# A change to a kernel

A Trainium2 kernel in Tile for eight cores. Each change is traced through the code before it is run; then its result is given, and at the end why.

## The inputs

From the reference program:

~~~python
D_MODEL = 1024
BATCH = 1
SEQ = 512
DEPTH = 1
CTX_LEN = 256
GRID_W = 64
NORM_EPS = 1e-6
A_GROUPS = 8
A_WIDTH = 1024
A_GW = A_WIDTH // A_GROUPS
A_CHUNK = 128
B_HEADS = 8
B_HEAD_DIM = 128
B_WIDTH = B_HEADS * B_HEAD_DIM
B_CHUNK = 64
SHORT_CONV = 3
D_FF = 2816
FFN_CONV = 3
OFF_K = 0
OFF_V = OFF_K + B_WIDTH
OFF_BA = OFF_V + B_WIDTH
OFF_Q = OFF_BA + 4 * B_HEADS
OFF_Z = OFF_Q + B_WIDTH
OFF_U = OFF_Z + B_WIDTH
OFF_AV = OFF_U + A_WIDTH
OFF_GA = OFF_AV + A_WIDTH
OFF_GB = OFF_GA + D_MODEL
IN_COLS = OFF_GB + D_MODEL
STATE_COLS = OFF_Q
kernel_name = 'hybrid_gmlp_gdn_dit_block'
_first_inputs = setup_float32
_narrow_inputs = setup_float32
~~~

The reference program's inputs, by name, type and shape, before any split over the cores:

~~~text
x: bfloat16 [1, 512, 1024]
c: bfloat16 [1, 1024]
ctx: bfloat16 [1, 256, 1024]
c_ctx: bfloat16 [1024]
w_mod: bfloat16 [1, 1024, 6144]
b_mod: bfloat16 [1, 6144]
norm1_g: bfloat16 [1, 1024]
w_in: bfloat16 [1, 1024, 8224]
conv_qkv: bfloat16 [1, 3, 3072]
a_log: bfloat16 [1, 2, 8]
dt_bias: bfloat16 [1, 2, 8]
onorm_g: bfloat16 [1, 128]
w_proj_b: bfloat16 [1, 1024, 1024]
a_ln_g: bfloat16 [1, 1024]
a_ln_b: bfloat16 [1, 1024]
a_ws: bfloat16 [1, 8, 128, 128]
a_bs: bfloat16 [1, 8, 128]
w_proj_a: bfloat16 [1, 1024, 1024]
w_out: bfloat16 [1, 1024, 1024]
norm2_g: bfloat16 [1, 1024]
w_up: bfloat16 [1, 1024, 5632]
ffn_conv_w: bfloat16 [1, 3, 2816]
ffn_conv_b: bfloat16 [1, 2816]
w_down: bfloat16 [1, 2816, 1024]
final_g: bfloat16 [1024]
~~~

## The kernel

This version passes the check below. Parts that the changes do not touch are left out, as marked.

~~~python
import numpy as np
import ml_dtypes
from concourse import mybir
import concourse.bass as bass
BF = mybir.dt.bfloat16
F32 = mybir.dt.float32
I32 = mybir.dt.int32
I16 = mybir.dt.int16
ALU = mybir.AluOpType
AF = mybir.ActivationFunctionType
G8 = [list(range(8))]
EPS = 1e-6
D = 1024
NB = 1056 + 1024
OFF_K, OFF_V, OFF_BA, OFF_Q = 0, 1024, 2048, 2080
OFF_Z, OFF_U, OFF_AV, OFF_GA = 3104, 4128, 5152, 6176
A8 = ("core_a", "core_b", "hbm")
LEVELS = [1, 2, 4, 8, 16, 32, 64]
def input_shard_spec():
    return {
        "x": (None, A8, None),
        "ctx": (None, A8, None),
# ... lines 23 to 32 left out
def _const_table():
# ... lines 34 to 38 left out
    def add(name, m):
        nonlocal pos
        cols[name] = (pos, pos + m.shape[1])
        pos += m.shape[1]
        mats.append(m.astype(np.float32))
    add("id", p == f)
    add("ones", np.ones((128, 128)))
    add("tf", p <= f)
# ... lines 47 to 58 left out
def kernel(tc, ins, outs):
    nc = tc.nc
    V, S, T, P = nc.vector, nc.scalar, nc.tensor, nc.gpsimd
# ... lines 62 to 69 left out
    def bank(name, shape, dt=F32, tag="b"):
        return ps.tile(shape, dt, name=name, tag=tag, bufs={"b": 5, "f": 2, "a": 1}[tag])
    cur = [eb]
    def tile(name, shape, dt=BF, pool=None, tag=None):
        return (pool or cur[0]).tile(shape, dt, name=name, **({"tag": tag, "bufs": 1} if tag else {}))
# ... lines 75 to 77 left out
    def C(name):
        a, b = ccol[name]
        return cst[:, a:b]
# ... lines 81 to 88 left out
    def rows(eng, t, r0, ap, n=128):
        k = ap.shape[-1] // n
        eng.dma_start(out=t[r0 : r0 + k, 0:n], in_=ap.rearrange("o (k p) -> (o k) p", p=n))
# ... lines 92 to 99 left out
    rows(nc.scalar, prn, 0, ins["norm1_g"])
    S.activation(one1[:], one1[:], AF.Tanh)
    rows(P, prn, 8, b_mod[:, bass.ds(pid * 256, 256)])
    alog = tile("alog", [128, 2])
    dtb = tile("dtb", [128, 2])
    P.dma_start(out=alog[:], in_=ins["a_log"].rearrange("o d h -> o (d h)").broadcast_to([128, 2]))
    P.dma_start(out=dtb[:], in_=ins["dt_bias"].rearrange("o d h -> o (d h)").broadcast_to([128, 2]))
    cvp = tile("cvp", [3, 3, 128])
    P.dma_start(out=cvp[:], in_=ins["conv_qkv"][0].rearrange("t (w c) -> t w c", w=3)[:, :, bass.ds(pid * 128, 128)])
    nc.scalar.dma_start(out=cst[:, 256:], in_=ctab[:, 256:])
    def wslice(name, off, n=128):
        t = tile(name, [128, 8, n], tag=name)
        d = nc.sync.dma_start(out=t[:], in_=w_in[:, bass.ds(pid * n + off, n)].rearrange("(k p) f -> p k f", p=128))
        return t, d
# ... lines 114 to 130 left out
    def ld(eng, out_, in_):
        later.append(eng.dma_start(out=out_, in_=in_))
# ... lines 133 to 137 left out
    lnb = tile("lnb", [128, 128])
    ld(nc.sync, lnb[:], ins["a_ln_b"].broadcast_to([128, 128]))
    ong = tile("ong", [128, 128])
    ld(nc.sync, ong[:], ins["onorm_g"].broadcast_to([128, 128]))
    wm2 = tile("wm2", [128, 8, 512])
    ld(nc.sync, wm2[:], w_mod[:, bass.ds(pid * 512 + 2048, 512)].rearrange("(k p) f -> p k f", p=128))
# ... lines 144 to 146 left out
    ld(nc.sync, ffp[3:4, 0:352], ins["ffn_conv_b"][:, :])
    r8 = lambda ap: ap.rearrange("o (k p) -> (o k) p", p=128)
    ld(nc.sync, prb[0:8, :], r8(ins["norm2_g"]))
    ld(nc.sync, prb[8:16, :], r8(ins["final_g"].rearrange("(o d) -> o d", o=1)))
    ld(nc.sync, prb[16:20, :], r8(b_mod[:, bass.ds(pid * 512 + 2048, 512)]))
    def big(name, src, k, n, pool=None):
        t = tile(name, [128, k, n], pool=pool)
        for h in range(0, k, 2):
            later.append(nc.sync.dma_start(out=t[:, h : h + 2, :], in_=src[h * 128 : (h + 2) * 128, :].rearrange("(k p) f -> p k f", p=128)))
        return t
# ... lines 157 to 162 left out
    m2g = tile("m2g", [128, 8, 4], F32, pool=sb)
    lsg = tile("lsg", [128, 8, 8], F32, pool=sb)
    gag = [tile(f"gag{j}", [128, 8, 64], pool=sb) for j in range(2)]
    usg = tile("usg", [128, 8, 64], pool=sb)
    og = tile("og", [128, 8, 64], pool=sb)
    allout = [xg, cg, m1g, m2g, lsg, *gag, usg, og]
    ccx = [None, None]
    def open_cc(stack, tiles):
        ccx[0] = stack.enter_context(tc.collective(replica_groups=G8, shared_outs=[t[:] for t in tiles], sems=len(tiles)))
        ccx[1] = iter(ccx[0].sems)
# ... lines 173 to 175 left out
        def __init__(self, ins):
            self.ins = ins
    def gather(dst, src, pat="R p f -> S p R f", rearr=False):
        cc = ccx[0]
        sem = next(ccx[1])
        n0 = len(nc.cur_bb.bb.instructions)
        inc = cc.remote_dma_broadcast_einops(dst, src, remote_sem=sem, **{"rearrange" if rearr else "repeat": pat})
        trig = [i_ for i_ in nc.cur_bb.bb.instructions[n0:] if isinstance(i_, mybir.InstRemoteDMABroadcastHostgenTriggerAnt)][-1]
        cc.wait_inc(sem, inc, acquire=[dst])
        return Trigger(trig)
    def order(i_, j_, cls=mybir.DependencyClass.NoSync):
        tc.add_manual_dep(i_.ins, j_.ins.name, mybir.DependencyInfo(cls, mybir.DependencyReason.DATA), reason="order")
        return i_
    def nosync(i_, j_):
        return order(i_, j_)
    def sync(i_, j_):
        return order(i_, j_, mybir.DependencyClass.Sync)
    def warm(n, after):
        p = bank("warm", [128, 512], F32, "f")
        for _ in range(n):
            after = nosync(T.matmul(p[:], C("id"), cst[:, 0:512], start=True, stop=True), after)
        return after
    def rsqrt(x, shape, name):
        y = tile(name + "_y", shape, F32)
        t = tile(name + "_t", shape, F32)
        V.tensor_scalar(t[:].bitcast(I32), x.bitcast(I32), 1, None, ALU.logical_shift_right)
        V.tensor_scalar(y[:].bitcast(I32), t[:].bitcast(I32), -1, 0x5F3759DF, ALU.mult, ALU.add)
        for _ in range(2):
            V.scalar_tensor_tensor(t[:], x, -0.5, y[:], ALU.mult, ALU.mult)
            V.tensor_tensor(t[:], t[:], y[:], ALU.mult)
            V.scalar_tensor_tensor(y[:], t[:], 1.5, y[:], ALU.add, ALU.mult)
        return y
# ... lines 208 to 212 left out
    def power(x, shape, name, e, op0=None, s0=0.0):
        y = tile(name, shape, F32)
        if op0 is not None:
            P.tensor_scalar(y[:], x, s0, None, op0)
            x = y[:]
        return y, P.tensor_tensor(y[:], x, pws[e][0 : shape[0], 0:1].broadcast_to(shape), ALU.pow)
    sqj = tile("sqj", [96, D], tag="sqj")
    ssa = tile("ssa", [96, 2], F32)
# ... lines 221 to 223 left out
    yz = [(l, d) for l in range(6) for d in range(2)]
    zero = lambda l, d: P.memset(Yt[d][l][:].rearrange("p a b -> p (a b)").bitcast(I32), 0)
    for l, d in yz[:4]:
        zero_i = zero(l, d)
# ... lines 228 to 231 left out
    th = tile("cth", [128, 16], F32)
    nosync(S.activation(th[:], pT[:, 0:16], AF.Tanh, scale=0.5), sq_i)
    V.scalar_tensor_tensor(th[:], th[:], 1.0, pT[:, 0:16], ALU.add, ALU.mult)
    cT = tile("cT", [128, 8, 2], pool=sb)
    cT_i = V.tensor_scalar(cT[:].rearrange("p k v -> p v k"), th[:].rearrange("p (v k) -> p v k", v=2), 0.5, None, ALU.mult)
    ssx = tile("ssx", [96, 1], F32)
    ssx_i = nosync(V.tensor_scalar(ssx[:], ssa[:, 0:1], ssa[:, 1:2], 1.0 / D, ALU.add, ALU.mult), cT_i)
    rsx, rsx_i = power(ssx[:], [96, 1], "rsx", -0.5)
    nosync(rsx_i, zero_i)
    xn = tile("xn", [96, D], tag="xn")
    xn_i = V.tensor_scalar(xn[:, 0:512], xin[:, 0:512], rsx[:], None, ALU.mult)
    xn2_i = S.activation(xn[:, 512:1024], xin[:, 512:1024], AF.Copy, scale=rsx[:])
    m1p = bank("m1p", [128, 2, 2])
    for j in range(2):
        for k in range(8):
            m1_i = T.matmul(m1p[:, j, :], wm1[:, k, j * 128 : (j + 1) * 128], cT[:, k, :], start=k == 0, stop=k == 7)
    pnp = bank("pnp", [128, 10], BF)
    nosync(T.transpose(pnp[:], prn[:, :], cst[0:10, 0:10]), m1_i)
    pN = tile("pN", [128, 10], F32)
    nosync(V.tensor_copy(pN[:], pnp[:]), xn_i)
    n1T, b1T = pN[:, 0:8], pN[:, 8:10]
    m1s = tile("m1s", [128, 2, 2], F32)
    V.tensor_tensor(m1s[:], m1p[:], b1T.unsqueeze(2).broadcast_to([128, 2, 2]), ALU.add)
    fl = lambda t: t[:].rearrange("p a b -> p (a b)")
    fl3 = lambda t: t[:].rearrange("p r a b -> p r (a b)")
    gather(m1g[:], fl(m1s))
    cxp = bank("cxp", [128, 8, 32], BF)
# ... lines 259 to 265 left out
    A1 = tile("A1", [128, 8, 2], F32)
    V.scalar_tensor_tensor(A1[:], m1v[:, 8:16, :], 1.0, n1T.unsqueeze(2).broadcast_to([128, 8, 2]), ALU.add, ALU.mult)
    xts = tile("xts", [128, 8, 64])
    cts = tile("cts", [128, 8, 32])
    ctf = tile("ctf", [128, 8, 32], F32)
    bc = lambda ap, n: ap.broadcast_to([128, 8, n])
    V.tensor_tensor(ctf[:], cxp[:], bc(A1[:, :, 1:2], 32), ALU.mult)
    V.tensor_tensor(cts[:], ctf[:], bc(m1v[:, 0:8, 1:2], 32), ALU.add)
    gather(fl3(cg), fl(cts))
    gate = None
    for k in range(8):
        if k % 2:
            ins_ = V.tensor_scalar(xts[:, k, :], xtp[k % 2][:, k // 2, :], A1[:, k, 0:1], m1v[:, k, 0:1], ALU.mult, ALU.add)
        else:
            ins_ = S.activation(xts[:, k, :], xtp[k % 2][:, k // 2, :], AF.Identity, scale=A1[:, k, 0:1], bias=m1v[:, k, 0:1])
        pgate = ins_
    gather(fl3(xg), fl(xts))
    def pg(i_):
        tc.add_manual_dep(i_.ins, pgate.ins.name, mybir.DependencyInfo(mybir.DependencyClass.Sync, mybir.DependencyReason.DATA), reason="keep the queue free")
        return i_
    def tok_mm(outf, h, nt, w, after=None):
        for t in range(nt):
            for k in range(8):
                i_ = T.matmul(outf(t), h[:, k, 128 * t : 128 * t + 128], w[:, k, :], start=k == 0, stop=k == 7)
                if after is not None:
                    order(i_, after)
        return i_
    pe = [None]
    def pe_order(i_):
        if pe[0] is not None:
            order(i_, pe[0])
        pe[0] = i_
        return i_
    def mm(o, l, r, start, stop):
        return pe_order(T.matmul(o, l, r, start=start, stop=stop))
    def tr(o, i_):
        return pe_order(T.transpose(o, i_, C("id")))
    fills = []
    def fill(n):
        for _ in range(min(n, len(fills))):
            fills.pop(0)()
    hx = tile("hx", [128, 8, 512])
    hc = tile("hc", [128, 8, 256])
# ... lines 309 to 313 left out
    wbs = tile("wbs", [128, 8, 4])
    wbs_i = pg(P.tensor_copy(wbs[:].unsqueeze(3), wba[:].rearrange("p k (c h) -> p k c h", h=8)[:, :, :, bass.ds(pid, 1)]))
    nosync(wbs_i, hc_i)
    for l, d in yz[4:]:
        nosync(zero(l, d), wbs_i)
    for k in range(8):
        hx_i = V.tensor_copy(hx[:, k, :].rearrange("p (r f) -> p r f", r=8), xg[:, :, k, :])
# ... lines 321 to 323 left out
    def proj_c(w, h, n, tag):
        st = {}
        def go(k):
            if k == 0:
                st["p"] = bank("pj", [128, n], F32, tag)
            mm(st["p"][:].rearrange("p (r f) -> p r f", r=8), w[:, k, :], h[:, :, k, :], k == 0, k == 7)
            if k == 7:
                st["r"] = eb.tile([128, n], BF, name="cvr", tag=f"cvr{n}", bufs=2)
                st["i"] = S.activation(st["r"][:], st["p"][:], AF.Copy)
        return st, [lambda k=k: go(k) for k in range(8)]
    def conv_c(st, wi, n, dst, tag, after=None):
        s2 = {}
        def go(k):
            r = st["r"]
            if k == 0:
                s2["y"] = bank("cv", [128, n], F32, tag)
            y = s2["y"]
            if k == 0:
                mm(y[:], dg[:, 3 * wi + 1, :], r[:], True, False)
            elif k == 1:
                mm(y[:, 1:n], dg[:, 3 * wi, :], r[:, 0 : n - 1], False, False)
            else:
                mm(y[:, 0 : n - 1], dg[:, 3 * wi + 2, :], r[:, 1:n], False, True)
                u = eb.tile([128, n], BF, name="cvu", tag=f"cvu{n}", bufs=2)
                t_ = s2["t"] = S.activation(u[:], y[:], AF.Tanh, scale=0.5)
                if after is not None:
                    nosync(t_, after[0])
                s2["v"] = V.scalar_tensor_tensor(dst, u[:], 1.0, y[:], ALU.add, ALU.mult)
        return s2, [lambda k=k: go(k) for k in range(3)]
    def run(ts):
        for t_ in ts:
            t_()
    def toks(src, n, nm, tag, evac):
        st = {}
        def go(t):
            if t == 0:
                st["tp"] = bank("tp" + nm, [128, n, 128], BF, tag)
            tr(st["tp"][:, t, :], src[:, t * 128 : (t + 1) * 128])
            if t == n - 1:
                evac(st["tp"])
        return [lambda t=t: go(t) for t in range(n)]
    def proj_tm(w, tag, st):
        def go(t, k):
            if t == 0 and k == 0:
                st["p"] = bank("pt", [128, 4, 128], F32, tag)
            st["i"] = mm(st["p"][:, t, :], hx[:, k, 128 * t : 128 * t + 128], w[:, k, :], k == 0, k == 7)
        return [lambda t=t, k=k: go(t, k) for t in range(4) for k in range(8)]
    def proj_cm(w, j0, tag, done):
        st = {}
        def go(b, k):
            if b == 0 and k == 0:
                st["p"] = bank("pu", [128, 512], F32, tag)
            mm(st["p"][:, 256 * b : 256 * b + 256].rearrange("p (r f) -> p r f", r=4), w[:, k, j0 : j0 + 128], xg[:, 4 * b : 4 * b + 4, k, :], k == 0, k == 7)
            if b == 1 and k == 7:
                done(st["p"])
        return [lambda b=b, k=k: go(b, k) for b in range(2) for k in range(8)]
    kT = tile("kT", [128, 768])
    qT = tile("qT", [128, 512])
    vT = tile("vT", [128, 768])
    st_kc, t_kc = proj_c(wk, cg, 256, "b")
# ... lines 384 to 389 left out
    for i in range(9):
        i_ = V.tensor_scalar(dg[:, i, :], C("id"), cvT[:, i // 3, i % 3 : i % 3 + 1], None, ALU.mult)
        if i > 2:
            order(i_, hx_i)
    run(conv_c(st_kc, 0, 256, kT[:, 0:256], "b")[1])
    xrp = bank("xrp", [128, 8, 64], BF, "b")
    xrp_0 = None
# ... lines 397 to 407 left out
    za = tile("za", [128, 6, 2], F32)
    V.tensor_tensor(za[:], bap[:, :, 2:4], dtb[:].unsqueeze(1).broadcast_to([128, 6, 2]), ALU.add)
    zab = tile("zab", [128, 6, 2], F32)
    zab_i = V.scalar_tensor_tensor(zab[:], za[:], -1.0, za[:], ALU.mult, ALU.min)
    tb = tile("tb", [128, 6, 2], F32)
    tb_i = S.activation(tb[:], bap[:, :, 0:2], AF.Tanh, scale=0.5)
    ze_i = S.activation(zab[:], zab[:], AF.Exp)
    kcv, t_ = conv_c(st_kx, 0, 512, kT[:, 256:768], "b")
    run(t_)
    nosync(kcv["t"], ze_i)
    order(kcv["v"], zab_i)
    eal = tile("eal", [128, 2], F32)
    nosync(S.activation(eal[:], alog[:], AF.Exp), pgate)
    zln = tile("zln", [128, 6, 2], F32)
    ln_i = nosync(S.activation(zln[:], zab[:], AF.Ln, bias=1.0), kcv["t"])
    nosync(ln_i, tb_i)
    lexp_i = nosync(S.activation(one1[:], one1[:], AF.Exp), ln_i)
    sq = tile("rksq", [128, 6, 128], tag="rksq")
    order(V.tensor_tensor(sq[:].rearrange("p t f -> p (t f)"), kT[:], kT[:], ALU.mult), zab_i)
# ... lines 427 to 438 left out
    njs = tile("njs", [128, 2, 6], F32)
    V.tensor_tensor(njs[:], beta[:], rk2[:].unsqueeze(1).broadcast_to([128, 2, 6]), ALU.mult)
    kk = []
    for t0, n in ((0, 4), (4, 2)):
# ... lines 443 to 447 left out
    kkj = tile("kkj", [128, 2, 6, 128], tag="kkj")
    kj = lambda d, a, n: njs[:, d, a : a + n].unsqueeze(2).broadcast_to([128, n, 128])
    ka_i = V.tensor_tensor(kkj[:, 0, 0:4, :], kk[0][:], kj(0, 0, 4), ALU.mult)
    kb_i = V.tensor_tensor(kkj[:, 0, 4:6, :], kk[1][:], kj(0, 4, 2), ALU.mult)
    V.scalar_tensor_tensor(zln[:], za[:], 0.0, zln[:], ALU.max, ALU.add)
    g = tile("g", [128, 2, 6], F32)
    g_i = V.scalar_tensor_tensor(
        g[:].rearrange("p d t -> p t d"), zln[:], -1.0, eal[:].unsqueeze(1).broadcast_to([128, 6, 2]), ALU.mult, ALU.mult
    )
    for i_ in (ka_i, kb_i):
        nosync(i_, g_i)
    st_vc, t_vc = proj_c(wv, cg, 256, "f")
    st_vx, t_vx = proj_c(wv, xg, 512, "f")
    run(t_vc)
    gt = tile("gt", [128, 2, 6, 128], tag="gt")
    E = tile("E", [128, 2, 6, 128])
# ... lines 464 to 474 left out
    gl = tile("gl", [128, 12])
    nosync(P.tensor_copy(gh[:], gf), gtp_i)
    gl_i = P.tensor_tensor(gl[:], gf, gh[:], ALU.subtract)
    qk4 = tile("qk4", [128, 6], F32)
    nosync(P.tensor_scalar(qk4[:], kss[:], 0.25, None, ALU.mult), gl_i)
    irk, _ = power(qk4[:], [128, 6], "irk", 0.5)
    for d in range(2):
# ... lines 482 to 485 left out
        e1 = bank("e1", [128, 4, 128])
        mm(e1[:], C("id"), C("nb" if d else "nf").unsqueeze(1).broadcast_to([128, 4, 128]), True, False)
        mm(e1[:], st, gt[:, d, 2:6, :], False, True)
        e_i = S.activation(E[:, d, 2:6, :], e1[:], AF.Exp)
        if d == 0:
            run(t_av[16:24])
    for t in (4, 5):
        nosync(S.activation(kkj[:, 1, t, :], kk[1][:, t - 4, :], AF.Copy, scale=njs[:, 1, t : t + 1]), e_i)
    for i_ in (ka_i, kb_i):
        nosync(i_, gtv_i)
    order(V.tensor_tensor(kkj[:, 1, 0:4, :], kk[0][:], kj(1, 0, 4), ALU.mult), gtv_i)
    cup = bank("cup", [128, 36])
# ... lines 498 to 501 left out
    ex_i = S.activation(ex[:].rearrange("p a d t -> p (a d t)"), cup[:], AF.Exp)
    nosync(ex_i, e_i)
    MT = tile("MT", [128, 2, 6, 128])
    for d in range(2):
# ... lines 506 to 512 left out
    run(t_av[24:32])
    va = tile("va", [128, 4, 128])
    lst = tile("lst", [128, 2, 4], F32)
    for t in range(4):
        g_i = S.activation(va[:, t, :], av["p"][:, t, :], AF.Gelu_apprx_tanh, accum_out=lst[:, 0, t : t + 1])
        nosync(g_i, ex_i)
    gelu_i = [g_i]
    Ti = [tile(f"Ti{d}", [128, 6, 128]) for d in range(2)]
    Ri = [tile(f"Ri{d}", [128, 6, 128]) for d in range(2)]
    idb = C("id").unsqueeze(1).broadcast_to([128, 6, 128])
    for d in range(2):
        nosync(P.tensor_copy(Ti[d][:], idb), hc_i)
        nosync(P.tensor_copy(Ri[d][:], idb), hc_i)
    def half(ap, hi, s):
        v = ap.rearrange("p m (b h s) -> p m b h s", h=2, s=s)
        return v[:, :, :, 1 if hi else 0, :]
    def wide(ap, s):
        return ap.rearrange("p (b s) -> p b s", s=s).unsqueeze(1).broadcast_to([128, 6, 64 // s, s])
    chains = {}
    def chained(key, i_):
        if key in chains:
            order(i_, chains[key])
        chains[key] = i_
        return i_
    def first_level(d):
        tcol = half(Ti[d][:], d == 1, 1)
        yp = bank("yp", [128, 6, 64, 1])
        for m in range(6):
            mm(yp[:, m], MT[:, d, m, :], tcol[:, m], True, True)
        chained("v", V.copy_predicated(tcol, wide(C(f"{'mb' if d else 'mf'}1").bitcast(I16), 1), yp[:]))
    def first_r(d):
        rcol, msk = half(Ri[d][:], d == 0, 1), C(f"{'mf' if d else 'mb'}1")
        if d:
            return chained("v", V.copy_predicated(rcol, wide(msk.bitcast(I16), 1), half(MT[:, d], d == 0, 1)))
        r1 = tile(f"r1{d}", [128, 6, 64, 1])
        P.tensor_tensor(r1[:], half(MT[:, d], d == 0, 1), wide(msk, 1), ALU.mult)
        return P.tensor_tensor(rcol, rcol, r1[:], ALU.add)
    Ys = {}
    def step_y(d, s):
        Y = Yt[d][LEVELS.index(s) - 1]
        tcol = half(Ti[d][:], d == 1, s)
        yp = bank("yp", [128, 6, 64 // s, s])
        for m in range(6):
            mm(yp[:, m], MT[:, d, m, :], tcol[:, m], True, True)
        chained("v", V.tensor_tensor(half(Y[:], d == 1, s), yp[:], wide(C(f"{'mb' if d else 'mf'}{s}"), s), ALU.mult))
        Ys[d] = Y
    pend = {}
    def pre_z(d, s):
        if s < 64:
            tcol = half(Ti[d][:], d == 1, s)
            zp = pend["z", d] = bank("zp", [128, 6, 64 // s, s])
            if d:
                mm(zp[:], C("id"), tcol, True, False)
    def step_z(d, s):
        if s == 64:
            return
        tcol, yc = half(Ti[d][:], d == 1, s), half(Ys[d][:], d == 1, s)
        zp = pend["z", d]
        for m in range(6):
            mm(zp[:, m], Ri[d][:, m, :], yc[:, m], d == 0, d == 0 or m == 5)
        if d:
            chained("s", S.copy(tcol, zp[:]))
        else:
            chained("v", V.tensor_tensor(tcol, tcol, zp[:], ALU.add))
    def step_w(d, s):
        rcol = half(Ri[d][:], d == 0, s)
        wp = bank("wp", [128, 6, 64 // s, s])
        if d:
            mm(wp[:], C("id"), rcol, True, False)
        for m in range(6):
            mm(wp[:, m], Ys[d][:, m, :], rcol[:, m], d == 0, d == 0 or m == 5)
        if d:
            chained("s", S.copy(rcol, wp[:]))
        else:
            chained("v", V.tensor_tensor(rcol, rcol, wp[:], ALU.add))
    ktok = tile("ktok", [128, 6, 128])
    nkg = tile("nkg", [128, 2, 6, 128])
    kd = tile("kd", [128, 2, 6, 128])
    vs = tile("vs", [128, 6, 128], tag="rksq")
    qtok = tile("qtok", [128, 4, 128])
    qg = tile("qg", [128, 2, 4, 128], tag="wq")
    QK = tile("QK", [128, 2, 4, 128], tag="xn")
    QKj = tile("QKj", [128, 2, 4, 128])
    qss = tile("rqss", [128, 4], F32)
    rq2 = tile("rq2", [128, 4], F32)
    col = lambda ap, n: ap.unsqueeze(2).broadcast_to([128, n, 128])
    def ev_k(tp):
        S.copy(ktok[:], tp[:])
        for d in range(2):
            nosync(P.tensor_tensor(nkg[:, d], ktok[:], col(nex[:, d], 6), ALU.mult), r0_i)
        for d in range(2):
            P.tensor_tensor(kd[:, d], ktok[:], col(jx[:, d], 6), ALU.mult)
    def ev_v(tp):
        for t in range(6):
            S.activation(vs[:, t, :], tp[:, t, :], AF.Copy, scale=irk[:, t : t + 1])
    def ev_q(tp):
        S.copy(qtok[:], tp[:])
        for d in range(2):
            P.tensor_tensor(qg[:, d], qtok[:], col(ex[:, 0, d, 2:6], 4), ALU.mult)
    qn = {}
    def q_norm(t):
        if t == 0:
            sq = tile("rqsq", [128, 4, 128])
            V.tensor_tensor(sq[:].rearrange("p t f -> p (t f)"), qT[:], qT[:], ALU.mult)
            qn["sq"], qn["p"] = sq, bank("rqssp", [128, 4], F32, "f")
        mm(qn["p"][:, t : t + 1], qn["sq"][:, t, :], C("ones")[:, 0:1], True, True)
        if t == 3:
            V.tensor_scalar(qss[:], qn["p"][:], 4 * EPS, None, ALU.add)
            V.tensor_scalar(rq2[:], qss[:], 16384.0 * EPS, None, ALU.mult)
    def qk_mm(t):
        if t == 0:
            qn["k"] = bank("qk", [128, 4, 128], F32, "f")
        mm(qn["k"][:, t, :], kT[:, (t + 2) * 128 : (t + 3) * 128], qT[:, t * 128 : (t + 1) * 128], True, True)
    def qk_done(d, h):
        for t in (2 * h, 2 * h + 1):
            S.activation(QKj[:, d, t, :], qn["k"][:, t, :], AF.Copy, scale=js[:, d, t + 2 : t + 3])
        if h:
            P.tensor_tensor(QK[:, d], QKj[:, d], E[:, d, 2:6, :], ALU.mult)
    st_q, t_q = proj_c(wq, xg, 512, "f")
    lt = {}
    awT = tile("awT", [128, 128])
    pB = tile("pB", [128, 34], F32, pool=sb)
    sc = tile("sc", [128, 128])
    def mix_a():
        p = bank("awp", [128, 128], BF, "f")
        tr(p[:], aw[:])
        S.copy(awT[:], p[:])
    def mix_b():
        p = bank("scp", [128, 128], F32, "f")
        mm(p[:], lnb[:], awT[:], True, False)
        mm(p[:], C("ones")[0:1, :], absr[:], False, True)
        S.copy(sc[:], p[:])
    def late_a():
        p = bank("prbp", [128, 34], BF, "f")
        pe_order(T.transpose(p[:, 0:21], prb[:], cst[0:21, 0:21]))
        for j in range(3):
            pe_order(T.transpose(p[:, 22 + 4 * j : 26 + 4 * j], ffp[:, j * 128 : (j + 1) * 128], cst[0:4, 0:4]))
        S.copy(pB[:, 0:21], p[:, 0:21])
        S.copy(pB[:, 22:34], p[:, 22:34])
    zs_ = {}
    t_z = proj_tm(wz, "a", zs_)
    zz = tile("zz", [128, 4, 128])
    zt = tile("zt", [128, 4, 128])
    def z_done():
        p = zs_["p"]
        S.activation(zt[:], p[:], AF.Tanh, scale=0.5)
        for t in range(4):
            V.scalar_tensor_tensor(zz[:, t], zt[:, t], 1.0, p[:, t], ALU.add, ALU.mult)
        P.tensor_tensor(zz[:], zz[:], ong[:].unsqueeze(1).broadcast_to([128, 4, 128]), ALU.mult)
    def zf(n):
        return [t_z.pop(0) for _ in range(n)]
    fills += t_vx[4:] + t_q
    fills += toks(kT, 6, "k", "f", ev_k)
    fills += conv_c(st_vc, 1, 256, vT[:, 0:256], "f", gelu_i)[1]
    fills += zf(3)
    fills += conv_c(st_vx, 1, 512, vT[:, 256:768], "f", gelu_i)[1]
    fills += zf(2)
    fills += conv_c(st_q, 2, 512, qT[:], "f", gelu_i)[1]
    fills += zf(3)
    fills += toks(vT, 6, "v", "f", ev_v)
    fills += zf(2)
    fills += toks(qT, 4, "q", "f", ev_q)
    fills += zf(2)
    fills += [lambda t=t: q_norm(t) for t in range(4)]
    fills += [late_a] + zf(1) + [mix_a] + zf(1)
    fills += [lambda t=t: qk_mm(t) for t in range(4)] + [mix_b]
    first_level(0)
    r0_i = first_r(0)
    run(t_vx[:4])
    first_level(1)
    fill(2)
    step_y(0, 2)
    first_r(1)
    fill(2)
    step_y(1, 2)
    fill(2)
    for n_, s in enumerate(LEVELS[1:]):
        pre_z(0, s)
        pre_z(1, s)
        step_z(0, s)
        fill(1)
        step_w(0, s)
        fill(2)
        step_z(1, s)
        fill(2)
        if s < 64:
            step_y(0, 2 * s)
        fill(2)
        step_w(1, s)
        fill(1)
        if s < 64:
            step_y(1, 2 * s)
        fill(2)
        if n_ == 0:
            vsq = tile("vsq", [128, 128])
            for t in range(4):
                S.activation(vsq[:], va[:, t, :], AF.Square, accum_out=lst[:, 1, t : t + 1])
            gather(lsg[:], fl(lst))
    uT = tile("uT", [128, 512])
    gs = tile("gs", [128, 2, 512], tag="wk")
    t_u = proj_cm(wu, 0, "f", lambda p: S.activation(uT[:], p[:], AF.Gelu_apprx_tanh))
    def g_done(p, j):
        S.activation(gs[:, j, :], p[:], AF.Tanh, scale=0.5)
        gather(gag[j][:], gs[:, j, :], "R p (S f) -> S p R f", True)
    t_g = [t_ for j in range(2) for t_ in proj_cm(wg, j * 128, "f", lambda p, j=j: g_done(p, j))]
    A2 = tile("A2", [128, 8], F32, pool=sb)
    vln = tile("vln", [128, 4, 128])
    us = tile("us", [128, 4, 128])
    m2v = m2g[:].rearrange("p r j -> p (r j)")
    def late_m(j):
        if j == 0:
            lt["m"] = bank("m2p", [128, 4], F32, "a")
        for k in range(8):
            mm(lt["m"][:, j : j + 1], wm2[:, k, j * 128 : (j + 1) * 128], cT[:, k, 0:1], k == 0, k == 7)
    def late_done():
        m2s = tile("m2s", [128, 4], F32)
        V.tensor_tensor(m2s[:], lt["m"][:], pB[:, 16:20], ALU.add)
        gather(m2g[:], m2s[:])
        V.scalar_tensor_tensor(A2[:], m2v[:, 16:24], 1.0, pB[:, 0:8], ALU.add, ALU.mult)
    def ln_stats():
        lsum = tile("lsum", [128, 8], F32)
        nosync(V.tensor_reduce(lsum[:], lsg[:].rearrange("p r f -> p f r"), axis=mybir.AxisListType.X, op=ALU.add), lt['sv'])
        V.tensor_scalar(lsum[:], lsum[:], 1.0 / D, None, ALU.mult)
        lvar = tile("lvar", [128, 4], F32)
        P.tensor_tensor(lvar[:], lsum[:, 0:4], lsum[:, 0:4], ALU.mult)
        P.tensor_tensor(lvar[:], lsum[:, 4:8], lvar[:], ALU.subtract)
        lrs, _ = power(lvar[:], [128, 4], "lrs", -0.5, ALU.add, EPS)
        lt['s'], lt['r'] = lsum, lrs
    def ln_apply():
        lsum, lrs = lt['s'], lt['r']
        for t in range(4):
            nosync(V.tensor_scalar(vln[:, t, :], va[:, t, :], lsum[:, t : t + 1], lrs[:, t : t + 1], ALU.subtract, ALU.mult), lt['on'])
    def mix_c():
        p = bank("smp", [128, 4, 128], F32, "f")
        for t in range(4):
            mm(p[:, t, :], vln[:, t, :], awT[:], True, True)
        V.scalar_tensor_tensor(us[:], p[:], pB[:, 20:21], sc[:].unsqueeze(1).broadcast_to([128, 4, 128]), ALU.mult, ALU.add)
        V.tensor_tensor(us[:].rearrange("p t f -> p (t f)"), us[:].rearrange("p t f -> p (t f)"), uT[:], ALU.mult)
        gather(usg[:], us[:].rearrange("p t f -> p (t f)"), "R p (S f) -> S p R f", True)
    WU = tile("WU", [128, 2, 6, 256])
    AT = tile("AT", [128, 2, 6, 128], tag="gt")
    GT = tile("GT", [128, 2, 4, 128], tag="sqj")
    St = tile("St", [128, 2, 6, 128], tag="kkj")
    orders = ([0, 1, 2, 3, 4, 5], [1, 0, 5, 4, 3, 2])
    def wu_part(i, n=0):
        for d in range(2):
            fill(n * d)
            m0 = min(orders[d][i], orders[d][i + 1])
            wu_p = bank("wup", [128, 2, 256])
            for e in range(2):
                mm(wu_p[:, e, 0:128], Ri[d][:, m0 + e, :], nkg[:, d, m0 + e, :], True, True)
                mm(wu_p[:, e, 128:256], Ri[d][:, m0 + e, :], vs[:, m0 + e, :], True, True)
            (S.copy if d else V.tensor_copy)(WU[:, d, m0 : m0 + 2, :], wu_p[:])
    def at_part(i, n=0):
        for d in range(2):
            fill(n * d)
            m = orders[d][i]
            ap_ = bank("atp", [128, 128])
            mm(ap_[:], WU[:, d, m, 0:128], kd[:, d, m, :], True, True)
            V.scalar_tensor_tensor(AT[:, d, m, :], C("id"), ex[:, 2, d, m : m + 1], ap_[:], ALU.mult, ALU.add)
    def st_part(i):
        for d in range(2):
            m = orders[d][i]
            sp = bank("sp", [128, 128])
            mm(sp[:], kd[:, d, m, :], WU[:, d, m, 128:256], True, i == 0)
            if i > 0:
                mm(sp[:], AT[:, d, m, :], St[:, d, m, :], False, True)
            nxt = orders[d][i + 1]
            if d:
                S.copy(St[:, d, nxt, :], sp[:])
            else:
                lt["sv"] = V.tensor_copy(St[:, d, nxt, :], sp[:])
    def gt_part(i):
        for d in range(2):
            m = orders[d][i]
            gp = bank("gtp", [128, 128])
            mm(gp[:], qg[:, d, m - 2, :], C("id"), True, False)
            mm(gp[:], WU[:, d, m, 0:128], QK[:, d, m - 2, :], False, True)
            S.copy(GT[:, d, m - 2, :], gp[:])
    so = tile("so", [128, 4], F32)
    osq = tile("osq", [128, 2, 128])
    on = tile("on", [128, 4, 128])
    ops = {}
    def out_part(t):
        op = ops[t] = bank("op", [128, 128])
        mm(op[:], QK[:, 0, t, :], WU[:, 0, t + 2, 128:256], True, False)
        mm(op[:], QK[:, 1, t, :], WU[:, 1, t + 2, 128:256], False, False)
        mm(op[:], GT[:, 0, t, :], St[:, 0, t + 2, :], False, False)
        mm(op[:], GT[:, 1, t, :], St[:, 1, t + 2, :], False, True)
        S.activation(osq[:, t % 2], op[:], AF.Square, accum_out=so[:, t : t + 1])
        lt['on'] = V.tensor_tensor(on[:, t, :], op[:], zz[:, t, :], ALU.mult)
    fill(len(fills))
    fills += t_z + [z_done] + t_u + t_g
    fill(2)
    wu_part(0, 2)
    qk_done(0, 0)
    fill(4)
    wu_part(2)
    qk_done(0, 1)
    fill(6)
    at_part(1)
    st_part(0)
    qk_done(1, 0)
    fill(3)
    wu_part(4)
    qk_done(1, 1)
    fill(4)
    st_part(1)
    at_part(2, 1)
    fill(5)
    st_part(2)
    at_part(3)
    gt_part(3)
    fill(2)
    gt_part(2)
    fill(3)
    st_part(3)
    ln_stats()
    at_part(4)
    gt_part(4)
    gt_part(5)
    fill(1)
    st_part(4)
    out_part(1)
    out_part(2)
    fill(1)
    out_part(0)
    out_part(3)
    ln_apply()
    om = tile("om", [128, 4], F32)
    P.tensor_tensor(om[:, 1:3], so[:, 1:3], rq2[:, 1:3], ALU.add)
    ors = tile("ors", [128, 4], F32)
    P.tensor_tensor(ors[:, 1:3], om[:, 1:3], pws[-0.5][:, 0:1].broadcast_to([128, 2]), ALU.pow)
    om3, so3, rq3, or3 = [t_[:, 0:4:3] for t_ in (om, so, rq2, ors)]
    P.tensor_tensor(om3, so3, rq3, ALU.add)
    P.tensor_tensor(or3, om3, pws[-0.5][:, 0:1].broadcast_to([128, 2]), ALU.pow)
    dgo = tile("dgo", [128, 4, 128])
    for t in (1, 2, 0, 3):
        V.tensor_scalar(dgo[:, t, :], C("id"), ors[:, t : t + 1], 64.0 * 128.0**-0.5, ALU.mult, ALU.mult)
    fill(12)
    otp = bank("otp", [128, 512])
    for t in (1, 2, 0, 3):
        mm(otp[:, t * 128 : t * 128 + 128], on[:, t, :], dgo[:, t, :], True, True)
    oT = tile("oT", [128, 512])
    S.copy(oT[:, 0:256], otp[:, 0:256])
    S.copy(oT[:, 256:512], otp[:, 256:512])
    gather(og[:], oT[:], "R p (S f) -> S p R f", True)
    mix_c()
    for j in range(4):
        late_m(j)
        fill(2)
    late_done()
    fill(len(fills))
    wu_src = ins["w_up"][0].rearrange("(k p) f -> p k f", p=128)
    yts = [(d, l) for l in range(6) for d in range(2)]
    def ytile(i_, name, shape):
        return tile(name, shape, pool=sb, tag="Y%d%d" % yts[i_])
    wup = [[], []]
    for e in range(2):
        for i in range(4):
            t_ = ytile(4 * e + i, f"wup{e}{i}", [128, 2, 352])
            nc.sync.dma_start(out=t_[:], in_=wu_src[:, 2 * i : 2 * i + 2, bass.ds(pid * 352 + 2816 * e, 352)])
            wup[e].append(t_)
    wdt = []
    for i in range(4):
        t_ = ytile(8 + i, f"wd{i}", [128, 3, 256])
        c = slice(256 * i, 256 * i + 256)
        nc.sync.dma_start(out=t_[:, 0:2, :], in_=ins["w_down"][0][0:256, c].rearrange("(k p) f -> p k f", p=128))
        nc.sync.dma_start(out=t_[0:96, 2, :], in_=ins["w_down"][0][256:352, c])
        wdt.append(t_)
    wupk = lambda e, k, a, n: wup[e][k // 2][:, k % 2, a : a + n]
    def proj64(w, src, tag):
        p = bank("p64", [128, 8, 64], F32, tag)
        for c in range(8):
            for k in range(8):
                mm(p[:, c, :], w[:, k, c * 128 : (c + 1) * 128], src[:, k, :], k == 0, k == 7)
        return p
    yap = proj64(wpa, usg, "f")
    mixa = tile("mixa", [128, 8, 64], pool=sb)
    mixa_i = V.scalar_tensor_tensor(mixa[:], gag[0][:], 1.0, yap[:], ALU.add, ALU.mult)
    es2.close()
    es1.close()
    lb = es.enter_context(tc.sbuf_pool(name="lb", bufs=1, reuse_waits="tile"))
    cur[0] = lb
    later.clear()
    mixb = tile("mixb", [128, 8, 64])
    x1 = tile("x1", [128, 8, 64], F32)
    xa = tile("xa", [128, 8, 64])
    q2 = tile("n2q", [128, 8, 64])
    act = [tile(f"act{h}", [128, 3, 256]) for h in range(2)]
    zpart = [tile("zpart0", [128, 8, 256])] + [tile(f"zpart1{i}", [128, 4, 256]) for i in range(2)]
    h2g = [tile(f"h2g{i}", [128, 8, 2, 64]) for i in range(4)]
    zg = [tile("zg0", [128, 8, 8, 32])] + [tile(f"zg1{i}", [128, 8, 4, 32]) for i in range(2)]
    fin = [tile("fin0", [32, 8, D])] + [tile(f"fin1{h}", [32, 8, D // 2]) for h in range(2)]
    r2g = tile("r2g", [128, 8, 64], F32)
    open_cc(es, h2g + [r2g] + zg + fin)
    hv = [slice(0, 4), slice(4, 8)]
    zero2 = tile("zero2", [128, 2, 64])
    V.memset(zero2[:], 0.0)
    onesf = tile("onesf", [64, 128], F32)
    V.memset(onesf[:], 1.0)
    idf = tile("idf", [64, 64], F32)
    V.tensor_copy(idf[:], C("id")[0:64, 0:64])
    sh2 = tile("sh2", [128, 8])
    V.tensor_copy(sh2[:], m2v[:, 8:16])
    gH = tile("gH", [128, 8], F32)
    V.tensor_scalar(gH[:], m2v[:, 0:8], 0.5, None, ALU.mult)
    gA = tile("gA", [128, 8], F32)
    V.tensor_tensor(gA[:], gH[:], A2[:], ALU.mult)
    xA = tile("xA", [128, 8, 64], F32)
    P.tensor_tensor(xA[:], xT[:], A2[:].unsqueeze(2).broadcast_to([128, 8, 64]), ALU.mult)
    def proj64h(w, src, h):
        p = bank("p64", [128, 4, 64])
        for c in range(4):
            for k in range(8):
                mm(p[:, c, :], w[:, k, (4 * h + c) * 128 : (4 * h + c + 1) * 128], src[:, k, :], k == 0, k == 7)
        return p
    for h in range(2):
        p = proj64h(wpb, og, h)
        mb_i = V.scalar_tensor_tensor(mixb[:, hv[h]], gag[1][:, hv[h]], 1.0, p[:], ALU.add, ALU.mult)
        if h:
            nosync(mb_i, mx_i)
        mx_i = V.tensor_tensor(mixb[:, hv[h]], mixa[:, hv[h]], mixb[:, hv[h]], ALU.add)
    pq = [bank("p64q", [128, 2, 64]) for _ in range(4)]
    for h in range(4):
        mm(pq[h][:], C("id"), zero2[:], True, False)
    for kh in range(2):
        for h in range(4):
            p = pq[h]
            ks = (2 * h, 2 * h + 1)
            for k2 in ks:
                for k in range(4 * kh, 4 * kh + 4):
                    mm(p[:, k2 % 2, :], wo[:, k, k2 * 128 : (k2 + 1) * 128], mixb[:, k, :], False, k == 7 and k2 % 2 == 1)
            if kh == 0:
                continue
            for k2 in ks:
                V.scalar_tensor_tensor(xa[:, k2, :], p[:, k2 % 2, :], gA[:, k2 : k2 + 1], xA[:, k2, :], ALU.mult, ALU.add)
            h2_i = gather(fl3(h2g[h]), xa[:, 2 * h : 2 * h + 2, :].rearrange("p a b -> p (a b)"))
            for k2 in ks:
                S.activation(x1[:, k2, :], p[:, k2 % 2, :], AF.Copy, scale=gH[:, k2 : k2 + 1])
    for h in range(2):
        V.tensor_tensor(x1[:, hv[h]], x1[:, hv[h]], xT[:, hv[h]], ALU.add)
        S.activation(q2[:, hv[h]], x1[:, hv[h]], AF.Square)
    cab = tile("cab", [128, 2, 3], F32)
    V.memset(cab[:], 0.0)
    cap = bank("cap", [128, 2, 3, 64], F32, "f")
    for e in range(2):
        for j in range(3):
            n = 128 if j < 2 else 96
            for k in range(8):
                mm(cap[0:n, e, j, :], wupk(e, k, j * 128, n), sh2[:, k : k + 1].broadcast_to([128, 64]), k == 0, k == 7)
    V.tensor_copy(cab[:, :, 0:2], cap[:, :, 0:2, 0])
    V.tensor_copy(cab[0:96, :, 2:3], cap[0:96, :, 2:3, 0])
    pv = pB[:, 22:34].rearrange("p (j t) -> p j t", t=4)
    ca = cab[:, 0, :]
    aB = tile("aB", [128, 3], F32)
    V.tensor_tensor(aB[:], pv[:, :, 0], pv[:, :, 1], ALU.add)
    V.tensor_tensor(aB[:], aB[:], pv[:, :, 2], ALU.add)
    V.tensor_tensor(aB[:], aB[:], ca, ALU.mult)
    V.tensor_tensor(aB[:], aB[:], pv[:, :, 3], ALU.add)
    aE = tile("aE", [128, 2, 3], F32)
    for h in range(2):
        V.scalar_tensor_tensor(aE[:, h, :], pv[:, :, 2 * h], -1.0, ca, ALU.mult, ALU.mult)
        V.tensor_tensor(aE[:, h, :], aE[:, h, :], aB[:], ALU.add)
    HN = [128, 128, 96]
    def mean_rms(q, n, name, after):
        p = bank(name + "p", [n, 1], F32, "f")
        for k in range(8):
            mm(p[:], q[:, k, :], C("ones")[:, 0:1], k == 0, k == 7)
        m = tile(name + "m", [n, 1], F32)
        V.tensor_scalar(m[:], p[:], 1.0 / D, EPS, ALU.mult, ALU.add)
        y, y_i = power(m[:], [n, 1], name, -0.5)
        nosync(y_i, after)
        return y
    ups = {}
    def up_mm(e, h, j, ks):
        n, b0, w = HN[j], 31 * h if e == 0 else 32 * h, 33 - e
        if 0 in ks:
            ups[e, h, j] = bank("fa" if e == 0 else "fb", [128, 8, w])
        p = ups[e, h, j]
        for k in ks:
            mm(p[0:n], wupk(e, k, j * 128, n), h2g[k // 2][:, :, k % 2, b0 : b0 + w], k == 0, k == 7)
    K8 = tuple(range(8))
    def up_a(h, j, ks=K8):
        up_mm(0, h, j, ks)
        b0, n = 31 * h, HN[j]
        u = lb.tile([128, 8, 33], F32, name="fa_u", tag="fa_u", bufs=2)
        V.tensor_tensor(u[0:n], ups[0, h, j][0:n], r2g[0:n, :, b0 : b0 + 33], ALU.mult)
        a = lb.tile([128, 8, 32], F32, name="fa_s", tag="fa_s", bufs=2)
        cw = [pv[0:n, j, t : t + 1] for t in range(4)]
        S.activation(a[0:n], u[0:n, :, h : h + 32], AF.Identity, scale=cw[1], bias=aB[0:n, j : j + 1])
        e0_ = 31 * h
        S.activation(a[0:n, :, e0_ : e0_ + 1], u[0:n, :, 32 * h : 32 * h + 1], AF.Identity, scale=cw[1], bias=aE[0:n, h, j : j + 1])
        if h == 0:
            V.scalar_tensor_tensor(a[0:n, :, 1:32], u[0:n, :, 0:31], cw[0], a[0:n, :, 1:32], ALU.mult, ALU.add)
# ... lines 1008 to 1011 left out
        ga = lb.tile([128, 256], BF, name="ga", tag="ga", bufs=2)
        S.activation(ga[0:n], a[0:n].rearrange("p r f -> p (r f)"), AF.Gelu_apprx_tanh)
        return ga
    def up_b(h, j, ga, ks=K8):
        up_mm(1, h, j, ks)
        n = HN[j]
        bb = lb.tile([128, 8, 32], F32, name="fb_s", tag="fb_s", bufs=2)
        V.tensor_tensor(bb[0:n], ups[1, h, j][0:n], r2g[0:n, :, 32 * h : 32 * h + 32], ALU.mult)
        bf = bb[0:n].rearrange("p r f -> p (r f)")
        if h == 1 and j == 2:
            V.scalar_tensor_tensor(act[h][0:n, j, :], bf, cab[0:n, 1, j : j + 1], ga[0:n], ALU.add, ALU.mult)
        else:
            P.tensor_scalar(bf, bf, cab[0:n, 1, j : j + 1], None, ALU.add)
            P.tensor_tensor(act[h][0:n, j, :], bf, ga[0:n], ALU.mult)
    def down(h, c, dp, js):
        for j in js:
            mm(dp[:], wdt[c // 2][0 : HN[j], j, c % 2 * 128 : c % 2 * 128 + 128], act[h][0 : HN[j], j, :], j == 0, j == 2)
        if 2 not in js:
            return
        z = zpart[1 + c // 4][:, c % 4, :] if h else zpart[0][:, c, :]
        if c % 2:
            S.activation(z, dp[:], AF.Copy, scale=m2v[:, 24 + c : 25 + c])
        else:
            V.tensor_scalar(z, dp[:], m2v[:, 24 + c : 25 + c], None, ALU.mult)
    x2, q3, xo, fo = [[tile(f"{nm}{h}", [128, 8, 32] if nm != "fo" else [32, 8, 128], F32 if nm == "x2" else BF) for h in range(2)] for nm in ("x2", "q3", "xo", "fo")]
    def zsum(h, z, c):
        n = c.stop - c.start
        zs = bank("zs", [128, n, 32], F32, "f")
        for r in range(8):
            mm(zs[:], C("id"), z[:, r], r == 0, r == 7)
        x_i = V.tensor_tensor(x2[h][:, c], zs[:], x1[:, c, 32 * h : 32 * h + 32], ALU.add)
        S.activation(q3[h][:, c], x2[h][:, c], AF.Square)
        V.tensor_tensor(xo[h][:, c], x2[h][:, c], pB[:, 8 + c.start : 8 + c.stop].unsqueeze(2).broadcast_to([128, n, 32]), ALU.mult)
        return x_i
    def final(h, r3, after=None):
# ... lines 1047 to 1050 left out
        if after is not None:
            nosync(f_i, after)
        fo_i = S.activation(fo[h][:, 4:8], fps[1][:], AF.Copy, scale=r3[:])
        if h == 0:
            gather(fin[0][:], fo[0][:].rearrange("p a b -> p (a b)"))
# ... lines 1056 to 1085 left out
    for c in range(8):
# ... lines 1087 to 1090 left out
        if c % 4 == 3:
            z = 1 + c // 4
            zg_i = gather(zg[z][:], zpart[z][:], "R p c (S f) -> S p R c f", True)
    rms3 = lambda h: mean_rms(q3[h], 32, f"r3{h}", zg_i)
    for i in range(2):
        zsum(0, zg[0][:, :, 4 * i : 4 * i + 4], slice(4 * i, 4 * i + 4))
# ... lines 1097 to 1107 left out
~~~

## The check

Each version is built for the chip and then run in the instruction-level simulator with its race detector on. The run must end, and the outputs must be finite and agree with the reference within bounds. A version can fail by a data race, a semaphore race, a deadlock, NaN or inf, wrong values, a read of memory that it has not written, or a refusal by the build. The simulator fills memory that was never written with NaN and refuses most reads of bytes that still belong to an earlier tile. Tile gives a tile its slot at its first write; tiles of one tag take their slots in the order in which the code first writes them, while other ready work may be reordered; a deadlock over slots is found when the kernel is built.

## Change 1, to the kernel above

~~~diff
--- before.py
+++ after.py
@@ -653,22 +653,22 @@
     t_z = proj_tm(wz, "a", zs_)
     zz = tile("zz", [128, 4, 128])
     zt = tile("zt", [128, 4, 128])
-    def z_done():
-        p = zs_["p"]
-        S.activation(zt[:], p[:], AF.Tanh, scale=0.5)
-        for t in range(4):
-            V.scalar_tensor_tensor(zz[:, t], zt[:, t], 1.0, p[:, t], ALU.add, ALU.mult)
-        P.tensor_tensor(zz[:], zz[:], ong[:].unsqueeze(1).broadcast_to([128, 4, 128]), ALU.mult)
+    def z_tanh():
+        S.activation(zt[:], zs_["p"][:], AF.Tanh, scale=0.5)
+    def z_gate(t):
+        V.scalar_tensor_tensor(zz[:, t], zt[:, t], 1.0, zs_["p"][:, t], ALU.add, ALU.mult)
+        if t == 3:
+            P.tensor_tensor(zz[:], zz[:], ong[:].unsqueeze(1).broadcast_to([128, 4, 128]), ALU.mult)
     def zf(n):
         return [t_z.pop(0) for _ in range(n)]
     fills += t_vx[4:] + t_q
     fills += toks(kT, 6, "k", "f", ev_k)
     fills += conv_c(st_vc, 1, 256, vT[:, 0:256], "f", gelu_i)[1]
-    fills += zf(3)
+    fills += zf(2)
     fills += conv_c(st_vx, 1, 512, vT[:, 256:768], "f", gelu_i)[1]
+    fills += zf(1)
+    fills += conv_c(st_q, 2, 512, qT[:], "f", gelu_i)[1]
     fills += zf(2)
-    fills += conv_c(st_q, 2, 512, qT[:], "f", gelu_i)[1]
-    fills += zf(3)
     fills += toks(vT, 6, "v", "f", ev_v)
     fills += zf(2)
     fills += toks(qT, 4, "q", "f", ev_q)
@@ -731,22 +731,24 @@
         V.scalar_tensor_tensor(A2[:], m2v[:, 16:24], 1.0, pB[:, 0:8], ALU.add, ALU.mult)
     def ln_stats():
         lsum = tile("lsum", [128, 8], F32)
-        nosync(V.tensor_reduce(lsum[:], lsg[:].rearrange("p r f -> p f r"), axis=mybir.AxisListType.X, op=ALU.add), lt['sv'])
+        V.tensor_reduce(lsum[:], lsg[:].rearrange("p r f -> p f r"), axis=mybir.AxisListType.X, op=ALU.add)
         V.tensor_scalar(lsum[:], lsum[:], 1.0 / D, None, ALU.mult)
         lvar = tile("lvar", [128, 4], F32)
         P.tensor_tensor(lvar[:], lsum[:, 0:4], lsum[:, 0:4], ALU.mult)
         P.tensor_tensor(lvar[:], lsum[:, 4:8], lvar[:], ALU.subtract)
         lrs, _ = power(lvar[:], [128, 4], "lrs", -0.5, ALU.add, EPS)
-        lt['s'], lt['r'] = lsum, lrs
+        lnm = tile("lnm", [128, 4], F32)
+        P.tensor_tensor(lnm[:], lsum[:, 0:4], lrs[:], ALU.mult)
+        P.tensor_scalar(lnm[:], lnm[:], -1.0, None, ALU.mult)
+        lt['s'], lt['r'] = lnm, lrs
     def ln_apply():
-        lsum, lrs = lt['s'], lt['r']
         for t in range(4):
-            nosync(V.tensor_scalar(vln[:, t, :], va[:, t, :], lsum[:, t : t + 1], lrs[:, t : t + 1], ALU.subtract, ALU.mult), lt['on'])
+            S.activation(vln[:, t, :], va[:, t, :], AF.Identity, scale=lt['r'][:, t : t + 1], bias=lt['s'][:, t : t + 1])
     def mix_c():
         p = bank("smp", [128, 4, 128], F32, "f")
         for t in range(4):
             mm(p[:, t, :], vln[:, t, :], awT[:], True, True)
-        V.scalar_tensor_tensor(us[:], p[:], pB[:, 20:21], sc[:].unsqueeze(1).broadcast_to([128, 4, 128]), ALU.mult, ALU.add)
+        nosync(V.scalar_tensor_tensor(us[:], p[:], pB[:, 20:21], sc[:].unsqueeze(1).broadcast_to([128, 4, 128]), ALU.mult, ALU.add), dgo_i)
         V.tensor_tensor(us[:].rearrange("p t f -> p (t f)"), us[:].rearrange("p t f -> p (t f)"), uT[:], ALU.mult)
         gather(usg[:], us[:].rearrange("p t f -> p (t f)"), "R p (S f) -> S p R f", True)
     WU = tile("WU", [128, 2, 6, 256])
@@ -802,12 +804,13 @@
         S.activation(osq[:, t % 2], op[:], AF.Square, accum_out=so[:, t : t + 1])
         lt['on'] = V.tensor_tensor(on[:, t, :], op[:], zz[:, t, :], ALU.mult)
     fill(len(fills))
-    fills += t_z + [z_done] + t_u + t_g
+    fills += t_z + [z_tanh] + t_u + t_g
     fill(2)
     wu_part(0, 2)
     qk_done(0, 0)
     fill(4)
     wu_part(2)
+    ln_stats()
     qk_done(0, 1)
     fill(6)
     at_part(1)
@@ -821,13 +824,16 @@
     at_part(2, 1)
     fill(5)
     st_part(2)
+    z_gate(0)
     at_part(3)
+    z_gate(1)
     gt_part(3)
     fill(2)
     gt_part(2)
+    z_gate(2)
+    z_gate(3)
     fill(3)
     st_part(3)
-    ln_stats()
     at_part(4)
     gt_part(4)
     gt_part(5)
@@ -838,7 +844,6 @@
     fill(1)
     out_part(0)
     out_part(3)
-    ln_apply()
     om = tile("om", [128, 4], F32)
     P.tensor_tensor(om[:, 1:3], so[:, 1:3], rq2[:, 1:3], ALU.add)
     ors = tile("ors", [128, 4], F32)
@@ -848,8 +853,9 @@
     P.tensor_tensor(or3, om3, pws[-0.5][:, 0:1].broadcast_to([128, 2]), ALU.pow)
     dgo = tile("dgo", [128, 4, 128])
     for t in (1, 2, 0, 3):
-        V.tensor_scalar(dgo[:, t, :], C("id"), ors[:, t : t + 1], 64.0 * 128.0**-0.5, ALU.mult, ALU.mult)
-    fill(12)
+        dgo_i = V.tensor_scalar(dgo[:, t, :], C("id"), ors[:, t : t + 1], 64.0 * 128.0**-0.5, ALU.mult, ALU.mult)
+    ln_apply()
+    fill(10)
     otp = bank("otp", [128, 512])
     for t in (1, 2, 0, 3):
         mm(otp[:, t * 128 : t * 128 + 128], on[:, t, :], dgo[:, t, :], True, True)
~~~

### Trace

1. The diff, in order.
- `z_done` becomes `z_tanh` (S reads `zs_["p"]`, tag "a", and writes `zt`) and `z_gate(t)` (V writes `zz[:, t]`; at t=3 P scales `zz` by `ong`).
- The `zf` counts around the convolutions go from 3, 2, 3 to 2, 1, 2.
- `ln_stats`: the NoSync edge to `lt['sv']` goes. A new F32 tile `lnm` [128,4] gets two P instructions. `lt['s']` now holds `lnm`.
- `ln_apply`: four V `tensor_scalar` become four S Identity activations. The edge to `lt['on']` goes.
- `mix_c`: a NoSync edge from the first `us` write to `dgo_i`.
- `fills += t_z + [z_tanh] + t_u + t_g`.
- `ln_stats()` moves to after `wu_part(2)`. The `z_gate` calls sit around `at_part(3)`, `gt_part(3)` and `gt_part(2)`.
- `ln_apply()` moves behind the `dgo` loop. `dgo_i` gets a name, and `fill(12)` becomes `fill(10)`.

2. Is `zt` written before `z_gate(0)`? `t_z` has 4 × 8 = 32 closures. The `zf` calls now pop 2+1+2+2+2+1+1 = 11 (before: 3+2+3+2+2+1+1 = 14). That leaves 21. After `fill(len(fills))` the new list is items 1–21 z matmuls, 22 `z_tanh`, 23–38 `t_u`, 39–54 the first half of `t_g`, 55–70 the second.
Running count: `fill(2)` 2; `wu_part(0, 2)` adds 0 at d=0 and 2 at d=1, so 4; `fill(4)` 8; `wu_part(2)` adds 0; `fill(6)` 14; `fill(3)` 17; `wu_part(4)` adds 0; `fill(4)` 21; `at_part(2, 1)` adds 1, so 22, which is `z_tanh`; `fill(5)` 27. `st_part(2)` and `z_gate(0)` follow. The last z matmul is item 21 and the tanh is item 22, so both are traced before the first gate. Every `zt` byte has a writer before its read.

3. Is the z accumulation whole when read? The bank is `[128, 4, 128]` F32, 2048 bytes, one bank. Group t runs k=0..7 with `k == 0` as start. The Trainium skill's PSUM page says that a first matmul clears the written bits over the whole bank but not the data. Groups t=0, 1, 2 are finished before the next group starts, because `t_z` is popped from the front and `mm` chains PE. Other PE work between them targets other banks. All four sums survive. `zs_["p"]` is looked up at call time and is bound once, at t=0, k=0.

4. Can the gates collide with another engine on that bank? The gate reads `zt`, which `z_tanh` wrote after reading the same bank, so V follows S. PE has left the bank by item 21. The next "a" tile in the printed code is `m2p`, first written in `late_m(0)` after all four gates; its slot waits for the last gate. A gate needs only `zt` and the z bank, nothing later than `m2p`, so that wait is no cycle.

5. Is `zz` whole for `out_part`? `z_gate(2)` and `z_gate(3)` come before `fill(3)`, `st_part(3)`, `st_part(4)` and `out_part(1)`. The P multiply over `zz` is traced inside `z_gate(3)`. `lt['on'] = V.tensor_tensor(on[:, t, :], op[:], zz[:, t, :], ALU.mult)` therefore depends on it for t=1, 2, 0, 3. The multiply is applied once.

6. The fill order before the main part: did fewer z closures shift a producer behind a consumer? The sequence conv v-context, conv v-x, conv q, `toks(vT)`, `toks(qT)`, `q_norm`, `qk_mm`, `mix_b` is unchanged, and `fill(len(fills))` empties the rest before `wu_part(0, 2)`. `vs`, `qg`, `awT`, `sc`, `rq2` and `pB` are thus still traced first. The sequence of "f" banks among these is unchanged as well.

7. Does `ln_stats` read `lsg` too early? `gather(lsg[:], fl(lst))` is traced at `n_ == 0` of the level loop, long before `wu_part(2)`, and `cc.wait_inc(sem, inc, acquire=[dst])` acquires the whole destination. `lst[:, 0]` comes from the Gelu accumulators, `lst[:, 1]` from the Square ones, eight columns in all. The reduce depends on the acquire.
Could V now block across cores? `lt["sv"]` has been set by no `st_part` at this place, so the old edge could not have stayed; its removal avoids a missing key. The edge carried order only, no data. With it gone the reduce can stand earlier on V, waiting for all eight sends. Each send needs `va`, `vsq` and `lst`, none derived from the reduce. Every core has the same program, and the send is ordered ahead of the consumer, so V on one core cannot hold back the send of another in a cycle. It costs time only.

8. The new arithmetic: `lnm` = mean × rstd × −1, from `lsum[:, 0:4]` after its 1/D scaling and from `lrs`. Both are written before, in [128,4] F32 SBUF. P touches no PSUM. Identity gives `va*r − mean*r`, equal to `(va − mean)*r` but for rounding. The Trainium skill's ScalarE page defines ACTIVATE as func(scale·in + bias) and allows per-partition pointer operands for both. Scale is `lt['r'][:, t : t + 1]` and bias is `lt['s'][:, t : t + 1]`, each [128,1]; they are not swapped. `lt['s']` has no other printed reader that wants the mean. `lnm` costs a few bytes per partition, so no sum is needed.

9. P neighbours: the second `lnm` instruction reads what the first wrote, on the same engine and the same partitions, and the read-after-write is tracked through the tile. S then depends on P for `lnm` and `lrs`. `vln` has its four slices written before `mix_c` reads them on PE.

10. `dgo_i` in `mix_c`: the name is assigned by the loop over (1, 2, 0, 3) in the enclosing kernel, and `mix_c()` is called afterwards. The edge puts `us` after the last `dgo` on V. `dgo` depends on `ors`, `so` and the `op` banks; none of these depends on `us`, `smp` or `vln`. No cycle. `us` holds smp only until that V instruction, and `dgo` needs no "f" bank.

11. Later fills. After item 27: `fill(2)` 29, `fill(3)` 32, `fill(1)` 33, `fill(1)` 34, then `fill(10)` 44. `uT` is written at item 38, before `mix_c` multiplies by it. At 44 the bank for items 39–54 is open in one "f" slot. `smp` needs the other, released by the `uT` Gelu. The qk bank was last read by `qk_done(1, 1)`, before item 23 opened its "f" bank. PE can advance to item 54 without needing a third slot.

12. `late_m` adds 4 × 2, so 52. The gather of `gag[0]` is at item 54, so it now follows the `m2g` gather; before, with 18 z closures left, it was item 51 of 46+8 = 54 and preceded it. Does this swap mix semaphores? `next(ccx[1])` hands out a fresh one per call, the nine outputs still get one each, and all cores swap alike. `A2` waits for `m2g`, whose sends need only `m2s`. `gag[0]` is first read by `mixa`, after `fill(len(fills))`. The swap closes.

13. SBUF tags shared by touched data: `gs` (tag "wk"), `St` (tag "kkj"), `AT` (tag "gt") and `GT` (tag "sqj") keep their order of first writes. `zt`, `zz`, `vln` and `va` carry no shared tag where printed, and `es1.close()` comes after all their readers.

14. Weighing: no fault was found. The riskiest access is the `zt` read of `z_gate(0)`, which depends on a count. It is closed by `at_part(2, 1)`, whose single fill is exactly item 22, with five more items before the gate. Second is the earlier cross-core wait on `lsg`, closed by the gather at `n_ == 0`. The forecast is a pass with unchanged values apart from rounding.

Verdict before the run: it passes the check (chance of passing: 93 in 100).

### Result

The version passed the check.

## Why change 1 passed

A near version read memory that it had not written, or went out of bounds:

~~~text
concourse.bass_interp.WorkerFailure: Worker process crashed during simulation: 1 (exit code 1), 2 (exit code 1), 3 (exit code 1), 6 (exit code 1), 8 (exit code 1)
Worker 1 raised RuntimeError: Attempt to read data for sbuf tensor zz_626 (id: 126) accessed memory that's uninitialized
(The other workers' errors are in this exception's `raised`, and on stderr.)
~~~

From that version to this one:

~~~diff
--- before.py
+++ after.py
@@ -805,6 +805,5 @@
         lt['on'] = V.tensor_tensor(on[:, t, :], op[:], zz[:, t, :], ALU.mult)
     fill(len(fills))
-    fills += t_z + [z_tanh] + t_u[:4] + [lambda: z_gate(0)] + t_u[4:7] + [lambda: z_gate(1)]
-    fills += t_u[7:10] + [lambda: z_gate(2)] + t_u[10:13] + [lambda: z_gate(3)] + t_u[13:] + t_g
+    fills += t_z + [z_tanh] + t_u + t_g
     fill(2)
     wu_part(0, 2)
@@ -826,8 +825,12 @@
     fill(5)
     st_part(2)
+    z_gate(0)
     at_part(3)
+    z_gate(1)
     gt_part(3)
     fill(2)
     gt_part(2)
+    z_gate(2)
+    z_gate(3)
     fill(3)
     st_part(3)
~~~

It holds because every slice of `zz` has a writer traced before `out_part` reads it. The easiest place to break is the count in front of `z_gate(0)`. The `zf` calls take 11 of the 32 z closures, so 21 remain and `z_tanh` is item 22. The fills before the gate run 2, 4, 8, 14, 17, 21, 22, 27, so `zt` and the whole z bank are written first. The direct calls `z_gate(0)` to `z_gate(3)` then precede `out_part(1)`, and the P multiply by `ong` stands inside `z_gate(3)`.

The near version put the gates into `fills`. There gate 0 is item 27, gate 1 item 31, gate 2 item 35 and gate 3 item 39. The fills reach 29, 32 and 33 by `out_part(1)` and `out_part(2)`, and 34 by `out_part(0)` and `out_part(3)`. So `zz[:, 2]` and `zz[:, 3]` were read before any writer was traced, and the `ong` multiply came later than all four reads. The message names `zz_626` as uninitialized; the reader is likely `out_part(2)`, the first in traced order with no writer. The rule comes from the code and the message: a read depends only on writers traced before it.

The trace in hindsight. The forecast was right. Steps 2 and 5 decided it: step 2 counts 21 z closures, the tanh at item 22 and 27 items before `z_gate(0)`; step 5 puts all four gates and the one multiply before `out_part`. Recounted, both hold. Steps 11 and 12 also recount: 34, 44 and 52 items, with the `gag[0]` gather at item 54. The pass settles, for the simulator, the earlier reduce over `lsg`, the swapped gather order and the `dgo_i` edge; it says nothing about a chip. No step rested on left-out lines.

To carry over. When work is split into parts and moved between a fill queue and direct calls, count the queue items popped before each consumer and check that every slice's writer, and any whole-tile update after them, is traced before the first read.
